# Widening the opening chunk of the first group from one row to two, with its load slices tied to `LEAD`

A Trainium2 kernel in Tile, reviewed for correctness before it was run.

## The reference

~~~python
import numpy as np
def setup_inputs():
    batch, seq, dim = 32, 512, 1024
    return {
        "x": np.random.randn(batch, seq, dim).astype(np.float32),
    }
def reference(x: np.ndarray) -> np.ndarray:
    return np.sum(x, axis=-1).astype(np.float32)
import numpy as _np_drawn
_drawn = setup_inputs
def setup_inputs():
    _np_drawn.random.seed(54002051)
    return _drawn()
~~~

## The kernel before

This version passed the check below.

~~~python
import concourse.bass as bass
import concourse.tile as tile
from concourse import bass_utils, mybir
F32 = mybir.dt.float32
ADD = mybir.AluOpType.add
COPY = mybir.ActivationFunctionType.Copy
X = mybir.AxisListType.X
BLOCKS = (32, 48, 48)
LEAD = 1
G = 16
BUFS = 3
ACT_ROWS = 7
CUT = 544
CUTS = (0, 9, 13, 15)
EARLY = 2
def row_sums(nc, x: bass.AP, out: bass.AP):
    P = nc.NUM_PARTITIONS
    x_flat = x.flatten_outer_dims()
    R, D = x_flat.shape
    C = R // P
    assert R % P == 0 and C == sum(BLOCKS) and all(n % G == 0 for n in BLOCKS)
    out_flat = out.rearrange("a (b c) -> (a b c)", c=1)
    def block(r0, n):
        x_b = x_flat[r0 : r0 + P * n].rearrange("(p c) d -> p (c d)", p=P)
        out_b = out_flat[r0 : r0 + P * n].rearrange("(p c) -> p c", p=P)
        return x_b, out_b
    def sbuf(name, n):
        return nc.alloc_sbuf_tensor(name, [P, n], F32)
    n_groups = C // G
    groups, stores = [], []
    r0 = 0
    for k, n in enumerate(BLOCKS):
        x_b, out_b = block(r0, n)
        res = sbuf(f"res{k}", n)
        for c in range(0, n, G):
            groups.append((x_b, res, c))
        stores.append((out_b, res, n))
        r0 += P * n
    x_z, res_z, c_z = groups[-1]
    xt = [sbuf(f"xt{i}", G * D) for i in range(BUFS)]
    tail = sbuf("tail", D + 16)
    pairs = [sbuf(f"pairs{i}", D // 2) for i in range(3)]
    names = [f"slot{i}" for i in range(BUFS)] + ["first", "piece0", "piece1", "piece2", "tail0"]
    names += ["tail1", "vec", "act", "early0", "early1", "early2", "store"]
    sems = {n: nc.alloc_semaphore(n) for n in names}
    slots = [sems[f"slot{i}"] for i in range(BUFS)]
    vec, act = sems["vec"], sems["act"]
    numbers = [s.num for s in sems.values()]
    assert numbers == list(range(numbers[0], numbers[0] + len(numbers)))
    count = {"vec": 0, "act": 0}
    def rows_dve(t, j, n, res, c):
        nc.vector.tensor_reduce(
            out=res[:, c : c + n],
            in_=t[:, j * D : (j + n) * D].rearrange("p (j d) -> p j d", d=D),
            axis=X,
            op=ADD,
        ).then_inc(vec, 1)
        count["vec"] += 1
    def rows_act(t, j, n, res, c):
        for i in range(n):
            v = t[:, (j + i) * D : (j + i + 1) * D]
            nc.scalar.activation(
                out=v, in_=v, func=COPY, accum_out=res[:, c + i : c + i + 1]
            ).then_inc(act, 1)
            count["act"] += 1
    def pairs_dve(t, a, b, acc, pairs):
        h = (a + b) // 2
        nc.vector.tensor_tensor_reduce(
            out=pairs[:, 0 : h - a], in0=t[:, a:h], in1=t[:, h:b], scale=1.0, scalar=0.0,
            op0=ADD, op1=ADD, accum_out=acc,
        ).then_inc(vec, 1)
        count["vec"] += 1
    last = xt[(n_groups - 1) % BUFS]
    x_0 = groups[0][0]
    loads = [(0, xt[0][:, 0:D], x_0[:, 0:D], sems["first"])]
    loads.append((0, xt[0][:, D : G * D], x_0[:, D : G * D], slots[0]))
    full = {0: 16}
    for b in range(1, n_groups - 1):
        x_b, _, c = groups[b]
        loads.append((b, xt[b % BUFS][:, :], x_b[:, c * D : (c + G) * D], slots[b % BUFS]))
        full[b] = (full[b - BUFS] if b >= BUFS else 0) + 16
    for k, (i, j) in enumerate(zip(CUTS, CUTS[1:])):
        src = x_z[:, (c_z + i) * D : (c_z + j) * D]
        loads.append((n_groups - 1, last[:, i * D : j * D], src, sems[f"piece{k}"]))
    for k, (i, j, gap) in enumerate(((0, CUT, 0), (CUT, D, 16))):
        e = (c_z + G - 1) * D
        src = x_z[:, e + i : e + j]
        loads.append((0, tail[:, i + gap : j + gap], src, sems[f"tail{k}"]))
    freed = {}
    nc.vector.memset(tail[:, CUT + 15 : CUT + 16], 0.0).then_inc(vec, 1)
    count["vec"] += 1
    nc.vector.wait_ge(sems["first"], 16)
    rows_dve(xt[0], 0, LEAD, groups[0][1], 0)
    for b, (_, res, c) in enumerate(groups[:-1]):
        j = LEAD if b == 0 else 0
        a = ACT_ROWS if b == n_groups - 2 else 0
        nc.vector.wait_ge(slots[b % BUFS], full[b])
        rows_dve(xt[b % BUFS], j, G - a - j, res, c + j)
        freed[b] = count["vec"]
    body_vec = count["vec"]
    for k in range(2):
        i, j = CUTS[k], CUTS[k + 1]
        nc.vector.wait_ge(sems[f"piece{k}"], 16)
        rows_dve(last, i, (j - i) // 2, res_z, c_z + i)
    nc.vector.wait_ge(sems["piece2"], 16)
    pairs_dve(last, (G - 3) * D, (G - 2) * D, res_z[:, c_z + G - 3 : c_z + G - 2], pairs[2])
    early_vec = count["vec"] - 1
    nc.vector.wait_ge(sems["tail0"], 16)
    pairs_dve(tail, 0, CUT, tail[:, CUT + 14 : CUT + 15], pairs[0])
    nc.vector.wait_ge(sems["tail1"], 16)
    nc.vector.wait_ge(vec, count["vec"])
    pairs_dve(tail, CUT + 14, D + 16, res_z[:, c_z + G - 1 : c_z + G], pairs[1])
    b = n_groups - 2
    _, res, c = groups[b]
    nc.scalar.wait_ge(slots[b % BUFS], full[b])
    rows_act(xt[b % BUFS], G - ACT_ROWS, ACT_ROWS, res, c + G - ACT_ROWS)
    body_act = count["act"]
    for k in range(2):
        i, j = CUTS[k], CUTS[k + 1]
        h = (j - i) // 2
        nc.scalar.wait_ge(sems[f"piece{k}"], 16)
        rows_act(last, i + h, j - i - h, res_z, c_z + i + h)
    nc.scalar.wait_ge(sems["piece2"], 16)
    rows_act(last, G - 2, 1, res_z, c_z + G - 2)
    for b, dst, src, s in loads:
        if b >= BUFS:
            nc.sync.wait_ge(vec, freed[b - BUFS])
        nc.sync.dma_start(out=dst, in_=src).then_inc(s, 16)
    nc.sync.wait_ge(sems["piece2"], 16)
    nc.sync.wait_ge(vec, body_vec)
    nc.sync.wait_ge(act, body_act)
    for k, (out_b, res, n) in enumerate(stores):
        m = n - G if k == len(stores) - 1 else n
        nc.sync.dma_start(out=out_b[:, 0:m], in_=res[:, 0:m]).then_inc(sems[f"early{k}"], 16)
    out_z = stores[-1][0]
    nc.sync.wait_ge(vec, count["vec"])
    nc.sync.wait_ge(act, count["act"])
    nc.sync.dma_start(out=out_z[:, c_z : c_z + G], in_=res_z[:, c_z : c_z + G]).then_inc(sems["store"], 16)
    for k in range(len(stores)):
        nc.sync.wait_ge(sems[f"early{k}"], 16)
    nc.sync.sem_clear(range(numbers[0], sems["store"].num))
    nc.sync.wait_ge(sems["store"], 16).then_inc(sems["store"], -16)
def tile_reduce_tiled_1024_kernel(tc: tile.TileContext, x: bass.AP, out: bass.AP):
    tc.close()
    tc.compile()
    nc = tc.nc
    row_sums(nc, x, out)
    sp = mybir.EngineType.SP
    fn = nc.m.functions[0]
    entry, body = None, None
    for blk in fn.blocks:
        ops = [i for i in blk.instructions if i.engine == sp]
        if entry is None:
            entry = blk
        elif any(i.opcode == "DMACopy" for i in ops):
            body = blk
            break
    code = list(body.instructions)
    loads = [i for i in code if i.engine == sp and i.opcode == "DMACopy"][:EARLY]
    for load in loads:
        assert not load.sync_info.on_wait
        code.remove(load)
    body.instructions = code
    code = list(entry.instructions)
    at = next(k for k, i in enumerate(code) if i.engine == sp and i.opcode == "Drain")
    code[at:at] = loads
    entry.instructions = code
_INS = ['x']
_OUTS = [((32, 512), 'float32')]
def kernel(**inputs):
    import numpy as _np
    import concourse.bacc as _bacc
    import concourse.tile as _tile
    from concourse import mybir as _mybir
    from concourse.bass_utils import run_bass_kernel_spmd as _run
    nc = _bacc.Bacc("TRN2", target_bir_lowering=False, num_devices=1)
    arrays, args = {}, []
    for name in _INS:
        a = _np.ascontiguousarray(inputs[name])
        if a.dtype.kind in "iu":
            a = a.astype(_np.int64)
        arrays[f"in_{name}_dram"] = a
        args.append(nc.dram_tensor(f"in_{name}_dram", a.shape, _mybir.dt.from_np(a.dtype), kind="ExternalInput").ap())
    for i, (shape, dtype) in enumerate(_OUTS):
        dt = _mybir.dt.from_np(_np.dtype(dtype))
        args.append(nc.dram_tensor(f"out_{i}_dram", shape, dt, kind="ExternalOutput").ap())
    with _tile.TileContext(nc) as tc:
        tile_reduce_tiled_1024_kernel(tc, *args)
    r = _run(nc, [arrays], core_ids=[0])
    got = tuple(r.results[0][f"out_{i}_dram"] for i in range(len(_OUTS)))
    return got[0]
~~~

## The change

The kernel sums rows of 1024 floats over 128 partitions, streaming eight groups of 16 rows per partition through three hand-managed SBUF slots. The first group is loaded in two pieces so that VectorE can start before the whole group has landed. This version makes the opening piece two rows instead of one and writes the split point of both loads as `LEAD * D`, so that the loads follow the same constant as the reductions.

~~~diff
--- before.py
+++ after.py
@@ -5,9 +5,9 @@
 ADD = mybir.AluOpType.add
 COPY = mybir.ActivationFunctionType.Copy
 X = mybir.AxisListType.X
 BLOCKS = (32, 48, 48)
-LEAD = 1
+LEAD = 2
 G = 16
 BUFS = 3
 ACT_ROWS = 7
 CUT = 544
@@ -71,10 +71,10 @@
         ).then_inc(vec, 1)
         count["vec"] += 1
     last = xt[(n_groups - 1) % BUFS]
     x_0 = groups[0][0]
-    loads = [(0, xt[0][:, 0:D], x_0[:, 0:D], sems["first"])]
-    loads.append((0, xt[0][:, D : G * D], x_0[:, D : G * D], slots[0]))
+    loads = [(0, xt[0][:, 0 : LEAD * D], x_0[:, 0 : LEAD * D], sems["first"])]
+    loads.append((0, xt[0][:, LEAD * D : G * D], x_0[:, LEAD * D : G * D], slots[0]))
     full = {0: 16}
     for b in range(1, n_groups - 1):
         x_b, _, c = groups[b]
         loads.append((b, xt[b % BUFS][:, :], x_b[:, c * D : (c + G) * D], slots[b % BUFS]))
~~~

## The check

The check is the build for the chip, then a run in the instruction-level simulator with its race detector on. The run must end, and the outputs must be finite and agree with the reference within bounds. The ways it can end:

A. it passes
B. a data race: two accesses to the same memory (SBUF, PSUM or DRAM) that nothing orders
C. a semaphore race: a wait that different increments can meet, or an increment or clear that is not ordered with a wait and can change what the wait sees
D. deadlock or hang: instructions wait on each other for ever, whether the build finds the cycle, the simulator stops, or the run times out
E. NaN or inf turns up in an output or on the way
F. wrong values: finite, but they differ from the reference by more than the check allows
G. a read of memory that was never written or still holds another tile's data, or an access out of bounds
H. the build refuses the kernel: no space, an operand or instruction that the hardware rules do not allow, or a check of the builder such as low-precision accumulation
I. the chip stops the program with an error

## The review, before the run

**The split of group 0.** This is the only place the change touches. The first load fills `xt[0][:, 0 : LEAD * D]`, columns 0..2047, and increments `first` by 16. The second fills `xt[0][:, LEAD * D : G * D]`, columns 2048..16383, and increments `slot0` by 16. The two cover the group exactly and do not overlap.

VectorE waits `sems["first"], 16` and then runs `rows_dve(xt[0], 0, LEAD, ...)`, which reads columns 0..2047 only. It then waits `slots[0]` at 16 and runs with `j = LEAD`, `n = 16 - 0 - 2 = 14`, reading columns 2048..16383 into `res0[:, 2:16]`. Every column read is covered by the semaphore waited on. The fault to look for was raising `LEAD` while the load still stopped at `D`; both slices were changed together, so it is absent. No literal one-row split remains elsewhere.

**Results.** `res0[:, 0:2]` and `res0[:, 2:16]` are disjoint and tile the group. The source uses the same column offsets as the destination, so rows are not shifted.

**Count of `vec`.** The number of instructions is unchanged: memset 1, lead 2, rest of group 0 gives 3, groups 1..6 give 4..9, the two piece reductions 10 and 11, and the three pair reductions 12..14. So `freed[0]` is 3, `freed[4]` is 7 and `body_vec` is 9. Group 3 reloads slot 0 after `vec >= 3`, when both reads of group 0 have completed. Pieces reload slot 1 after `vec >= 7`, when group 4 is done.

**Count of `act`.** It is 7 for the body, then 5, 2 and 1, for 15 in all. ScalarE first reads group 6, in slot 0, which is never loaded again. Its in-place writes cover rows 9..15, while VectorE reads rows 0..8.

**Slot semaphores.** `slot0` receives 16, 32 and 48 from groups 0, 3 and 6, and `full` holds the same values. Each later load waits for the earlier group to be consumed, so two loads on one slot semaphore are not in flight together.

**Hoisted loads.** `[:EARLY]` still takes exactly the `first` and `slot0` copies. Both have `b = 0`, so no `wait_ge` precedes them and `assert not load.sync_info.on_wait` holds. They write fresh memory, so moving them ahead of the entry drain creates no new conflict.

**Tail.** The memset writes column 559, the two loads write 0..543 and 560..1039, and the first pair reduction writes column 558. The last reduction covers 558..1039, two equal halves of 241. `nc.vector.wait_ge(vec, count["vec"])` orders it after both the memset and the accumulator write. Unchanged.

**Stores and clear.** The early stores wait for `vec >= 9` and `act >= 7`; for the last block they read columns 0..31, disjoint from the later writes to 32..47. The final store waits for 14 and 15. Those counts imply that both compute engines have passed all their waits before `sem_clear`, and SP waits for the early stores itself. Unchanged.

**Space and shapes.** Three slots of 65,536 bytes, 4,160 for `tail`, 6,144 for `pairs` and 512 for results make 207,424 bytes per partition. This is under the roughly 208 KiB that the Trainium skill's SBUF page gives as usable. No allocation changed. The two opening copies move 8,192 and 57,344 bytes per partition, no larger than the full-group copies of 65,536. A two-row `tensor_reduce` already occurs in piece 1.

**Numerics.** Each row of group 0 is still one fp32 reduction of 1024 values. Splitting 2/14 instead of 1/15 does not change the sum of any row.

**Least trusted place.** The rewriting of the instruction lists, which relies on the first two SP copies being free of waits. Their number and order are the same as in the passing version.

A 96%, B 1%, C 0.5%, D 0.5%, E 0.2%, F 0.5%, G 0.3%, H 0.8%, I 0.2%.

Forecast: A

## The result

The version passed the check. It also gave the right result on a Trainium2 chip.

## An earlier try

An earlier version of this change read memory that it had not written, or went out of bounds:

~~~text
RuntimeError: Attempt to read data for sbuf tensor xt0 (id: 9) accessed memory that's partially uninitialized
~~~

From that version to this one:

~~~diff
--- before.py
+++ after.py
@@ -72,8 +72,8 @@
         count["vec"] += 1
     last = xt[(n_groups - 1) % BUFS]
     x_0 = groups[0][0]
-    loads = [(0, xt[0][:, 0:D], x_0[:, 0:D], sems["first"])]
-    loads.append((0, xt[0][:, D : G * D], x_0[:, D : G * D], slots[0]))
+    loads = [(0, xt[0][:, 0 : LEAD * D], x_0[:, 0 : LEAD * D], sems["first"])]
+    loads.append((0, xt[0][:, LEAD * D : G * D], x_0[:, LEAD * D : G * D], slots[0]))
     full = {0: 16}
     for b in range(1, n_groups - 1):
         x_b, _, c = groups[b]
~~~

## Which parts matter

Each of these was run through the same check:

- the change without its part at lines 9 to 9 (from `LEAD = 1`) of the kernel before: passed the check
- the change without its part at lines 75 to 76 (from `loads = [(0, xt[0][:, 0:D], x_0[:, 0:D], sems["first"])]`) of the kernel before: read memory that it had not written, or went out of bounds ("RuntimeError: Attempt to read data for sbuf tensor xt0 (id: 9) accessed memory that's partially uninitialized")

## Why

**The opening read of slot 0.** VectorE waits `nc.vector.wait_ge(sems["first"], 16)` and then runs `rows_dve(xt[0], 0, LEAD, groups[0][1], 0)`. With `LEAD = 2` this reads columns 0..2047. The load behind `first` now writes `xt[0][:, 0 : LEAD * D]`, which is the same range, so the wait covers every column read.

The earlier try decides this point. It had `LEAD = 2` while the load still stopped at `D`, so `first` vouched only for columns 0..1023. Columns 1024..2047 belonged to the second load, which increments `slots[0]`, and VectorE had not yet waited on that. The simulator stopped with "accessed memory that's partially uninitialized" on `xt0`: one row had landed and the other had not.

The runs with a part left out agree. Without the new load slices the same message came back. Without `LEAD = 2` the slices evaluate to the old ones and the kernel passed. The two parts are therefore not symmetric: the new constant needs the new slices, while the new slices are harmless alone.

**The second load.** It starts at `LEAD * D`, where the first ends, on both source and destination. VectorE waits `nc.vector.wait_ge(slots[b % BUFS], full[b])` with 16, then reads from `j = LEAD` for 14 rows, which is columns 2048..16383. Two slips are possible here, both not run. If only the first slice had changed, both loads would write row 1, and the second write would not be ordered with the opening read. If only the second slice had changed, no load would write row 1 before VectorE read it.

**Semaphore counts.** The opening reduction is still one instruction, whatever `LEAD` is, and each of the two loads still adds 16 to its own semaphore. `vec` reaches 3 after group 0, so `freed[0]` stays 3 and the reload of slot 0 by group 3 still waits for both readers. The totals stay 14 for `vec` and 15 for `act`. Had `rows_dve` issued one instruction per row, the total would have been larger but still independent of `LEAD`, since the two calls for group 0 cover 16 rows together (not run).

**The two hoisted loads.** `[:EARLY]` takes the first two SP copies, which are still the `first` and `slot0` loads. Both have `b = 0`, so no wait precedes them and `assert not load.sync_info.on_wait` holds. Splitting group 0 into three loads instead of two would have changed which copies are moved (not run).

**Numerics.** Each row of group 0 is still one reduction of 1024 values. The split changes only which instruction covers row 1.

**What the evidence does not settle.** Whether the race detector would also have objected to the earlier try is not shown, because the uninitialised read ended that run. No value of `LEAD` other than 1 and 2 is shown as run. No timing is shown, so nothing tells whether the wider first chunk helps.

## On a chip

This version also gave the right result on a Trainium2 chip, so no difference from the simulator is shown, though nothing printed says how many chip runs were made. The split relies on a wait for the full 16 on a separate semaphore for each opening load; the Trainium skill's page "DMA: Bandwidth & Descriptors" says that only the full count shows that all data has landed. That is an argument from the page and the code, not from a chip run of the faulty version.

## The review in hindsight

The forecast was right. The deciding step was the comparison of each load's columns with the columns read after its wait: "The fault to look for was raising `LEAD` while the load still stopped at `D`; both slices were changed together, so it is absent." The earlier try was exactly that fault, and the run without the new slices brought it back.

The review also checked the second half of the split, columns 2048..16383, with its own semaphore, and recounted `vec` and `act` instead of assuming that they were unchanged. Its recount agrees with the code. It did not say how the mismatch would show itself, which turned out to be an uninitialised read; that was not needed for the forecast. No real flaw stands out.

## What to carry to other kernels

When a constant sets how much an instruction reads, find the load behind the wait in front of it and check that its range follows the same constant. Here `LEAD = 2` alone failed and the matching slices made it pass. In a split load, compare both sides of the boundary: where the first load ends, where the second starts, and which semaphore each read has waited on. Writing the boundary as an expression of the constant, as `LEAD * D` does here, is also harmless at the old value: that combination passed.
